# A change to a kernel

A Trainium2 kernel in Tile for eight cores. Each change is traced through the code before it is run; then its result is given, and at the end why.

## The inputs

From the reference program:

~~~python
D_MODEL = 2048
BATCH = 1
SEQ = 256
DEPTH = 1
GLA_HEADS = 4
GLA_DK = D_MODEL // (2 * GLA_HEADS)
GLA_DV = D_MODEL // GLA_HEADS
GLA_RANK = 16
GLA_TAU = 16.0
GLA_CHUNK = 64
FOX_HEADS = 8
FOX_DH = 128
FOX_BLOCK = 128
D_FF = 5632
CONV_W = 3
PLE_DIM = 256
LN_EPS = 1e-5
RMS_EPS = 1e-6
ALPHA = (2 * DEPTH) ** 0.25
BETA = (8 * DEPTH) ** -0.25
GLA_QK = GLA_HEADS * GLA_DK
GLA_V = GLA_HEADS * GLA_DV
FOX_W = FOX_HEADS * FOX_DH
SPLITS = (GLA_QK, GLA_QK, GLA_V, GLA_V, GLA_RANK,
          FOX_W, FOX_W, FOX_W, FOX_HEADS,
          D_MODEL, D_MODEL)
N_IN = sum(SPLITS)
kernel_name = "hybrid_gla_fox_gated_merge_deepnorm"
_drawn_inputs = setup_float32
def setup_float32(seed: int = 0) -> dict:
    key = jax.random.key(0)
    ks = jax.random.split(key, 24)
    f32 = jnp.float32
    def nrm(k, shape, scale):
        return jax.random.normal(k, shape, f32) * scale
    L = DEPTH
    return {
        "x": nrm(ks[0], (BATCH, SEQ, D_MODEL), 1.0),
        "p": nrm(ks[1], (DEPTH, BATCH, SEQ, PLE_DIM), 1.0),
        "w_in": nrm(ks[2], (L, D_MODEL, N_IN), D_MODEL ** -0.5),
        "w_gla_lr": nrm(ks[3], (L, GLA_RANK, GLA_QK), GLA_RANK ** -0.5),
        "b_gla_lr": nrm(ks[4], (L, GLA_QK), 0.1),
        "gla_norm_g": 1.0 + nrm(ks[5], (L, GLA_DV), 0.02),
        "b_forget": jax.random.uniform(ks[6], (L, FOX_HEADS), f32, 1.0, 5.0),
        "w_branch_gla": nrm(ks[7], (L, GLA_V, D_MODEL), GLA_V ** -0.5),
        "w_branch_fox": nrm(ks[8], (L, FOX_W, D_MODEL), FOX_W ** -0.5),
        "w_out": nrm(ks[9], (L, D_MODEL, D_MODEL), BETA * D_MODEL ** -0.5),
        "ln1_g": 1.0 + nrm(ks[10], (L, D_MODEL), 0.02),
        "ln1_b": nrm(ks[11], (L, D_MODEL), 0.02),
        "w_gate": nrm(ks[12], (L, D_MODEL, D_FF), D_MODEL ** -0.5),
        "w_up": nrm(ks[13], (L, D_MODEL, D_FF), D_MODEL ** -0.5),
        "conv_w": nrm(ks[14], (L, CONV_W, D_FF), CONV_W ** -0.5),
        "conv_b": nrm(ks[15], (L, D_FF), 0.02),
        "w_down": nrm(ks[16], (L, D_FF, D_MODEL), BETA * D_FF ** -0.5),
        "ln2_g": 1.0 + nrm(ks[17], (L, D_MODEL), 0.02),
        "ln2_b": nrm(ks[18], (L, D_MODEL), 0.02),
        "w_ple_gate": nrm(ks[19], (L, D_MODEL, D_MODEL), D_MODEL ** -0.5),
        "w_ple_proj": nrm(ks[20], (L, PLE_DIM, D_MODEL), BETA * PLE_DIM ** -0.5),
    }
def setup_float32(seed=0):
    import zlib
    import numpy as np
    out = dict(_drawn_inputs(seed))
    spreads = {}
    factors = {'w_gla_lr': 3.426,
     'b_gla_lr': 8.0,
     'gla_norm_g': 8.0,
     'ln1_g': 2.847,
     'ln1_b': 2.868,
     'conv_b': 8.0,
     'ln2_g': 2.95,
     'ln2_b': 2.962}
    for name, (base, spread) in spreads.items():
        noise = np.random.default_rng([zlib.crc32(name.encode()), seed]).standard_normal(out[name].shape)
        drawn = base * np.exp(spread * noise) if base else spread * noise
        out[name] = __import__('jax').numpy.asarray(drawn.astype(out[name].dtype))
    for name, factor in factors.items():
        out[name] = (out[name] * factor).astype(out[name].dtype)
    return out
def setup_inputs():
    return {k: jnp.asarray(v).astype(jnp.bfloat16) for k, v in setup_float32(0).items()}
~~~

## The kernel

This version passes the check below. Parts that the changes do not touch are left out, as marked.

~~~python
import numpy as np
from concourse import mybir, bass
BF = mybir.dt.bfloat16
F32 = mybir.dt.float32
ACTF = mybir.ActivationFunctionType
OP = mybir.AluOpType
ALPHA = 2.0 ** 0.25
ALL8 = ("core_a", "core_b", "hbm")
def input_shard_spec():
    last8 = (None, None, ALL8)
    vec8 = (None, ALL8)
    return {
        "w_gla_lr": (None, None, ("core_a", "core_b")),
        "b_gla_lr": (None, ("core_a", "core_b")),
        "gla_norm_g": (None, "hbm"),
        "w_branch_gla": last8,
        "w_branch_fox": last8,
        "w_out": last8,
        "ln1_g": vec8,
        "ln1_b": vec8,
        "w_gate": last8,
        "w_up": last8,
# ... lines 23 to 30 stand in the diff
def kernel(tc, ins, outs):
    nc = tc.nc
    PE, V, S, G, SP = nc.tensor, nc.vector, nc.scalar, nc.gpsimd, nc.sync
    groups = [list(range(8))]
    eye = np.eye(128, dtype=np.float32)
    tri = np.triu(np.ones((128, 128), np.float32))
    low = np.where(tri.T > 0, 0.0, -1e30).astype(np.float32)
    cst_np = np.concatenate([eye, tri, low], axis=1)
    pair_np = np.zeros((8, 8, 128), np.float32)
# ... lines 40 to 45 stand in the diff
    with tc.sbuf_pool(name="sb", bufs=1) as sb, tc.sbuf_pool(name="ar", bufs=1) as ar, \
            tc.psum_pool(name="ps", bufs=1) as pp, tc.manual_schedule():
# ... lines 48 to 54 stand in the diff
            base, size, used = regions[where]
            if new:
                used = 0
            n = int(np.prod(shape[1:])) * (2 if dt == BF else 4)
            n = (n + 31) // 32 * 32
            assert used + n <= size, (where, name, used, n, size)
            regions[where][2] = used + n
            return ar.tile(shape, dt, name=name, offset=base + used, tag=f"ar_{name}")
        def acc():
            return pp.tile([128, 512], F32, name="acc", tag="acc", bufs=4)
        def sm():
            return pp.tile([128, 512], F32, name="sm", tag="sm", bufs=2)
        def tpb():
            return pp.tile([128, 1024], BF, name="tpb", tag="tp", bufs=2)
        def xs(X):
            return slice(X * 128, (X + 1) * 128)
        H = range(2)
        SS8 = [T(f"SS8{X}", [8, 128], F32) for X in H]
        OF = [T(f"OF{X}", [128, 8, 128]) for X in H]
        OG = [T(f"OG{X}", [128, 8, 2, 128]) for X in H]
        MG = [T(f"MG{X}", [128, 8, 2, 128]) for X in H]
        XG = [T(f"XG{X}", [128, 8, 2, 128]) for X in H]
        X2G = XG
        LNS = [[T(f"LNS{n}{X}", [8, 256], F32) for X in H] for n in H]
# ... lines 79 to 82 left out
        with tc.collective(replica_groups=groups, shared_outs=shared, sems=30) as cc:
            sems = list(cc.sems)
            def send(dst, src, pat):
                s = sems.pop()
                inc = cc.remote_dma_broadcast_einops(dst, src, remote_sem=s, repeat=pat)
                cc.wait_inc(s, inc, acquire=[dst])
            S.preload_act_table_set("natural_log_exp_and_others")
            pid = SP.partition_id()
            vpid = V.partition_id()
            apid = S.partition_id()
            pair = pid >> 1
            sync = mybir.DependencyInfo(mybir.DependencyClass.Sync, mybir.DependencyReason.DATA)
            loads = []
            def load(dst, src, after=None, window=None):
                d = SP.dma_start(out=dst, in_=src)
                if after is not None:
                    tc.add_manual_dep(d.ins, after.ins.name, sync, reason="meter")
                elif window and len(loads) >= window:
                    tc.add_manual_dep(d.ins, loads[-window].ins.name, sync, reason="meter")
                loads.append(d)
                return d
            def kview(src):
                return src.rearrange("(j p) c -> p j c", p=128)
            def load_k(dst, src, parts=2, **kw):
                n = dst.shape[1] // parts
                for i in range(parts):
                    load(dst[:, i * n:(i + 1) * n], src[:, i * n:(i + 1) * n], **kw)
            cst = T("cst", [128, 384])
            G.dma_start(out=cst[:], in_=cst_d[:, :])
            xr = A("XR", "xr", [128, 2, 2048])
# ... lines 113 to 128 stand in the diff
            WGR = A("GR", "WGR", [128, 16, 256])
            WMA = A("MA", "WMA", [128, 16, 256])
# ... lines 131 to 151 stand in the diff
            ones = T("ones", [128, 128])
            V.memset(ones[:], 1.0)
            onesf = T("onesf", [128, 128], F32)
            V.memset(onesf[:], 1.0)
# ... lines 156 to 162 stand in the diff
            for t in H:
                V.memset(AT[t][:], 0.0)
            Uf = T("Uf", [128, 128], F32)
# ... lines 166 to 174 stand in the diff
            pT = T("pT", [128, 2, 256])
            xT = A("XT", "xT", [128, 16, 256])
            AX = T("AX", [128, 2, 256], F32)
            def x_transpose(X, h):
                t = tpb()
                for j in range(8):
                    c = (h * 8 + j) * 128
                    PE.transpose(t[:, j * 128:(j + 1) * 128], xr[:, X, c:c + 128], idb)
                V.tensor_copy(xT[:, h * 8:h * 8 + 8, xs(X)], t[:].rearrange("p (j t) -> p j t", j=8))
            def late_params():
                for nm, o in (("conv_w", crow[0:3, :]),):
                    S.dma_start(out=o, in_=ins[nm][0])
                S.dma_start(out=crow[3:4, :], in_=ins["conv_b"][:, :])
                S.dma_start(out=sel[:], in_=pair_d[:, bass.ds(apid * 128, 128)])
                S.dma_start(out=pr[:], in_=ins["p"][0, 0].rearrange("(t p) c -> p t c", p=128))
                S.dma_start(out=WPP[:], in_=ins["w_ple_proj"][0].rearrange("(j p) c -> p j c", p=128))
            def params_1():
                t = tpb()
                for h in H:
                    PE.transpose(t[:, h * 6:h * 6 + 6], prow[:, xs(h)], cst[0:6, 0:6])
                V.tensor_copy(PC[:], t[:, 0:12].rearrange("p (h c) -> p h c", h=2))
            def params_2():
                t = tpb()
                for j in range(5):
                    c = j * 128 if j < 4 else 576
                    PE.transpose(t[:, j * 4:j * 4 + 4], crow[:, c:c + 128], cst[0:4, 0:4])
                PE.transpose(t[64:128, 20:24], crow[:, 512:576], cst[0:4, 0:4])
                V.tensor_copy(CC[:, 0:5, :], t[:, 0:20].rearrange("p (h c) -> p h c", h=5))
                V.tensor_copy(CC[64:128, 5, :], t[64:128, 20:24])
                t = tpb()
                for h in H:
# ... lines 206 to 240 stand in the diff
                for d in H:
                    V.tensor_scalar(la[X][:, d, :], pu[:, xs(d)], PC[:, d, 0:1], -160.0, OP.add, OP.max)
                V.scalar_tensor_tensor(tb[X][:], la[X][:], -1.0, la[X][:], OP.mult, OP.min)
                S.activation(tb[X][:], tb[X][:], ACTF.Exp)
                S.activation(tb[X][:], tb[X][:], ACTF.Ln, bias=1.0)
                V.scalar_tensor_tensor(la[X][:], la[X][:], 0.0, tb[X][:], OP.min, OP.subtract)
                for d in H:
                    V.tensor_tensor_scan(B[:, d, xs(X)], onesf[:], la[X][:, d, :],
                                         0.0 if X == 0 else B[:, d, 127:128], OP.mult, OP.add)
                if X == 0:
                    V.tensor_scalar(BX[:, :, 0:1], B[:, :, 127:128], 1.0 / 16, None, OP.mult)
                    V.tensor_scalar(BX[:, :, 1:2], B[:, :, 127:128], -1.0 / 16, None, OP.mult)
            def decay_e(X):
                V.tensor_tensor(tb[X][:].rearrange("p d (g s) -> p (d g) s", s=16),
                                B[:, :, xs(X)].rearrange("p d (g s) -> p d g s", s=16),
                                B[:, :, xs(X)].rearrange("p d (g s) -> p d g s", s=16)[:, :, :, 7:8]
                                .to_broadcast([128, 2, 8, 16]), OP.subtract)
                S.activation(EQ[X][:], tb[X][:], ACTF.Exp, scale=1.0 / 16)
                for d in H:
# ... lines 260 to 276 stand in the diff
                V.tensor_scalar(nl[:], nl[:], -1.0, 0.0, OP.mult, OP.max)
                V.tensor_tensor(nl[:], nl[:], nt[:], OP.add)
                for X in H:
                    V.tensor_copy(NLb[:, X, :], nl[:, X:X + 1].to_broadcast([128, 128]))
            def proj(X, ws, name="acc"):
                p = acc()
                for i, (w, c) in enumerate(ws):
# ... lines 284 to 295 stand in the diff
                k = p[:, 256:512].rearrange("p (d t) -> p d t", d=2)
                V.scalar_tensor_tensor(QT[X][:], q, 1.0 / 16, EQ[X][:], OP.mult, OP.mult)
                S.copy(KS[X][:], k)
                if X == 1:
                    V.scalar_tensor_tensor(QX[:], q, 1.0 / 16, EX[1][:], OP.mult, OP.mult)
                else:
                    V.tensor_tensor(KX[:], k, EX[0][:], OP.mult)
                for d in H:
                    for h in H:
                        w = 64 * (h + 1)
                        o = KE[X][:, d, h * 4:h * 4 + 4, 0:w]
                        V.tensor_tensor(o, o, KS[X][:, d, 0:w].unsqueeze(1).to_broadcast([128, 4, w]), OP.mult)
            def fqk(X):
                p = proj(X, ((WF, 0), (WF, 1)))
                S.activation(FQ[:, X, :], p[:, 0:128], ACTF.Copy, scale=128.0 ** -0.5)
                S.copy(FK[:, X, :], p[:, 128:256])
            def sigmoid(out, src, tmp):
                V.tensor_scalar(tmp, src, -40.0, None, OP.max)
# ... lines 314 to 321 stand in the diff
                for c in H:
                    V.scalar_tensor_tensor(GS[X][:, c, :], p[:, xs(c)], PC[:, c, 1:2], GS[X][:, c, :], OP.mult, OP.mult)
            SG = [T(f"SG{X}", [128, 4, 128], F32) for X in H]
# ... lines 325 to 332 stand in the diff
            def fox_scores(X):
                w = 128 * (X + 1)
                ps = sm()
                PE.matmul(ps[:, 0:w], lhsT=FQ[:, X, :], rhs=FK[:].rearrange("p x t -> p (x t)")[:, 0:w], start=True, stop=False)
                PE.matmul(ps[:, 0:128], lhsT=NLb[:, 0, :], rhs=Uf[:], start=False, stop=False)
                if X == 1:
                    PE.matmul(ps[:, 128:256], lhsT=NLb[:, 0, :], rhs=onesf[:], start=False, stop=False)
                    PE.matmul(ps[:, 128:256], lhsT=NLb[:, 1, :], rhs=Uf[:], start=False, stop=False)
                PE.matmul(ps[:, X * 128:w], lhsT=idb, rhs=LOW, start=False, stop=True)
                V.tensor_reduce(mx[:, X:X + 1], ps[:, 0:w], mybir.AxisListType.X, OP.max, negate=True)
                S.activation(P[:, X, 0:w], ps[:, 0:w], ACTF.Exp, bias=mx[:, X:X + 1], accum_out=su[:, X:X + 1])
                V.reciprocal(su[:, X:X + 1], su[:, X:X + 1])
                V.tensor_scalar(P[:, X, 0:w], P[:, X, 0:w], su[:, X:X + 1], None, OP.mult)
            def fox_pt(X):
                t = tpb()
                for s in range(X + 1):
                    PE.transpose(t[:, xs(s)], P[:, X, xs(s)], idb)
                V.tensor_copy(PT[:, X:2 * X + 1, :], t[:, 0:128 * (X + 1)].rearrange("p (i t) -> p i t", i=X + 1))
            def fox_out(X):
                po = sm()
                for s in range(X + 1):
# ... lines 354 to 362 stand in the diff
                for g in range(8):
                    for d in H:
                        PE.matmul(pt[:, g * 16:g * 16 + 16], lhsT=KE[X][:, d, g, :],
                                  rhs=QT[X][:, d, g * 16:g * 16 + 16], start=(d == 0), stop=(d == 1))
                V.copy_predicated(AT[X][:], Ui[:], pt[:, 0:128])
                if X == 1:
                    px = sm()
                    for d in H:
                        PE.matmul(px[:, 0:128], lhsT=KX[:, d, :], rhs=QX[:, d, :], start=(d == 0), stop=(d == 1))
                    S.copy(AT[2][:], px[:, 0:128])
            def gla_o(X):
                pg = acc()
                for c in H:
                    if X == 1:
                        PE.matmul(pg[:, xs(c)], lhsT=VV[:, 0, xs(c)], rhs=AT[2][:], start=True, stop=False)
                    PE.matmul(pg[:, xs(c)], lhsT=VV[:, X, xs(c)], rhs=AT[X][:], start=(X == 0), stop=True)
                o = pg[:, 0:256].rearrange("p (c t) -> p c t", c=2)
                S.activation(sq[X][:], o, ACTF.Square)
                V.tensor_tensor(GO[X][:], o, GS[X][:], OP.mult)
            def gla_ss(X):
                pss = sm()
                for c in H:
                    PE.matmul(pss[0:1, 0:128], lhsT=ones[:, 0:1], rhs=sq[X][:, c, :], start=(c == 0), stop=(c == 1))
                V.tensor_copy(ssr[X][:], pss[0:1, 0:128])
                send(SS8[X][:], ssr[X][:], "R p f -> S (R p) f")
            def gla_norm(X):
                p8 = sm()
                PE.matmul(p8[:, 0:128], lhsT=sel[:], rhs=SS8[X][:], start=True, stop=True)
                S.activation(rs[X][:], p8[:, 0:128], ACTF.Ln, scale=1.0 / 512, bias=epsr[:, 0:1])
# ... lines 392 to 444 stand in the diff
            def branch(X):
                pf = acc()
                for c in H:
                    for r in range(8):
                        PE.matmul(pf[:, xs(c)], lhsT=WBF[:, r, xs(c)], rhs=OF[X][:, r, :], start=(r == 0), stop=(r == 7))
                V.tensor_tensor(t2[:], pf[:, 0:256].rearrange("p (c t) -> p c t", c=2), SG[X][:, 2:4, :], OP.mult)
                pg = acc()
                for c in H:
                    for k in range(16):
                        PE.matmul(pg[:, xs(c)], lhsT=WBG[:, k, xs(c)], rhs=OG[X][:, k // 2, k % 2, :],
                                  start=(k == 0), stop=(k == 15))
                V.tensor_tensor(t1[:], pg[:, 0:256].rearrange("p (c t) -> p c t", c=2), SG[X][:, 0:2, :], OP.mult)
                V.tensor_tensor(MS[:, X], t1[:], t2[:], OP.add)
                send(MG[X][:], MS[:, X], "R p c t -> S p R c t")
            Z = [A("MB", f"Z{X}", [128, 2, 128], F32, new=(X == 0)) for X in H]
            ZZ = [A("MB", f"ZZ{X}", [128, 2, 2, 128]) for X in H]
            X1 = [A("XT", f"X1{X}", [128, 2, 128]) for X in H]
            X2 = [T(f"X2{X}", [128, 2, 128]) for X in H]
            AXX = [A("MB", f"AXX{X}", [128, 2, 128], F32) for X in H]
            PPj = A("MB", "PPj", [128, 2, 256], F32)
            rows = [[A("XT", f"row{n}{X}", [1, 256], F32) for X in H] for n in H]
            def ln_z(X, psum, resid):
                V.tensor_tensor(Z[X][:], resid, psum[:, 0:256].rearrange("p (c t) -> p c t", c=2), OP.add)
                V.tensor_copy(ZZ[X][:, :, 0, :], Z[X][:])
                S.activation(ZZ[X][:, :, 1, :], Z[X][:], ACTF.Square)
            def ln_stats(n, X):
                st = sm()
                for c in H:
                    PE.matmul(st[0:1, 0:256], lhsT=ones[:, 0:1], rhs=ZZ[X][:, c].rearrange("p a t -> p (a t)"),
# ... lines 474 to 476 left out
            def ln_apply(n, X, out, dst):
                st = sm()
                PE.matmul(st[:, 0:256], lhsT=onesf[0:8, :], rhs=LNS[n][X][:], start=True, stop=True)
# ... lines 480 to 482 left out
                V.tensor_scalar(mu[:], st[:, 0:128], 1.0 / 2048, None, OP.mult)
                V.tensor_tensor(va[:], mu[:], mu[:], OP.mult)
                V.scalar_tensor_tensor(va[:], st[:, 128:256], 1.0 / 2048, va[:], OP.mult, OP.subtract)
                V.tensor_scalar(va[:], va[:], 0.0, None, OP.max)
                S.activation(va[:], va[:], ACTF.Ln, bias=epsr[:, 1:2])
                S.activation(va[:], va[:], ACTF.Exp, scale=-0.5)
                V.tensor_tensor(z[:], z[:], mu[:].unsqueeze(1).to_broadcast([128, 2, 128]), OP.subtract)
                V.tensor_tensor(z[:], z[:], va[:].unsqueeze(1).to_broadcast([128, 2, 128]), OP.mult)
                for c in H:
                    V.tensor_scalar(out[:, c, :], z[:, c, :], PC[:, c, 2 + 2 * n:3 + 2 * n], PC[:, c, 3 + 2 * n:4 + 2 * n],
                                    OP.mult, OP.add)
                send(dst[:], out[:], "R p c t -> S p R c t")
            po = [None, None]
            def out_mm(X, c):
                if c == 0:
                    po[X] = acc()
                for k in range(16):
                    PE.matmul(po[X][:, xs(c)], lhsT=WO[:, k, xs(c)], rhs=MG[X][:, k // 2, k % 2, :],
                              start=(k == 0), stop=(k == 15))
            def ple_proj():
                for X in H:
                    p = acc()
                    for j in H:
                        PE.matmul(p[:, 0:256], lhsT=pT[:, j, xs(X)], rhs=WPP[:, j, :], start=(j == 0), stop=(j == 1))
                    S.activation(PPj[:, X, :], p[:, 0:256], ACTF.Copy, scale=0.5)
            branch(0)
            branch(1)
            out_mm(0, 0)
            out_mm(0, 1)
            ln_z(0, po[0], AX[:, :, 0:128])
            out_mm(1, 0)
            ln_stats(0, 0)
            out_mm(1, 1)
            ln_z(1, po[1], AX[:, :, 128:256])
            ple_proj()
            ln_apply(0, 0, X1[0], XG[0])
            ln_stats(0, 1)
            GB = A("MA", "GB", [128, 6, 258], F32, new=True)
            V.memset(GB[:, :, 0:2], 0.0)
            def up_tile(X, col, i):
                p = acc()
                for k in range(16):
                    PE.matmul(p[:, 0:128], lhsT=WGA[i][:, k, col:col + 128], rhs=XG[X][:, k // 2, k % 2, :],
                              start=(k == 0), stop=(k == 15))
                return p
            def conv_h(X, j, ps, gp, up, h):
                c0 = 2 + X * 128
                S.copy(GB[ps, j, c0:c0 + 128], gp)
                y = T("y", [128, 128], F32, bufs=2)
                V.tensor_scalar(y[ps, :], GB[ps, j, c0 - 2:c0 + 126], CC[ps, j, 0:1], CC[ps, j, 3:4], OP.mult, OP.add)
# ... lines 533 to 547 stand in the diff
                u5 = A("GR", f"u5{X}", [128, 128], F32)
                u4 = A("GR", f"u4{X}", [128, 128], F32)
                S.copy(u5[hi, :], pu[lo, 0:128])
                S.copy(u4[lo, :], pu[hi, 0:128])
                S.copy(u4[hi, :], pm[lo, 0:128])
                h5 = T("h", [128, 128], BF, bufs=4)
                conv_h(X, 5, hi, pm[hi, 0:128], u5[hi, :], h5)
                send(HG[X][5][hi], h5[hi, :], "R p t -> S p R t")
                pg = up_tile(X, 256, 2)
                h4 = T("h", [128, 128], BF, bufs=4)
                conv_h(X, 4, full, pg[:, 0:128], u4[:], h4)
                send(HG[X][4], h4[:], "R p t -> S p R t")
            wd = ins["w_down"][0].rearrange("(r q) c -> q r c", q=704)
            WD = [A(n, f"WD{j}", [128, 8, 256], new=(w == 0))
# ... lines 562 to 574 stand in the diff
            for j in range(1, 4):
                up_full(0, j)
            up_rest(0)
            for X in H:
                V.tensor_scalar(AXX[X][:], X1[X][:], ALPHA, None, OP.mult)
            for j in range(4):
                up_full(1, j)
            up_rest(1)
            S.preload_act_table_set("natural_log_exp_and_others")
            def down(X, c, js):
                if c == 0 and js[0] == 0:
                    po[X] = acc()
                for j in js:
                    for r in range(8):
                        w, q = (WD[j], full) if j < 5 else (WDR, hi)
                        PE.matmul(po[X][:, xs(c)], lhsT=w[q, r, xs(c)], rhs=HG[X][j][q, r, :],
                                  start=(j == 0 and r == 0), stop=(j == 5 and r == 7))
            def ple(X):
                t = tpb()
                for c in H:
                    PE.transpose(t[:, xs(c)], X2[X][:, c, :], idb)
                xo = T("xo", [128, 256], F32, bufs=2)
                V.tensor_tensor(xo[:], t[:, 0:256], PPj[:, X, :], OP.add)
                p = acc()
                for k in range(16):
                    PE.matmul(p[:, 0:256], lhsT=X2G[X][:, k // 2, k % 2, :], rhs=WPL[:, k, :],
                              start=(k == 0), stop=(k == 15))
                sg = T("sg", [128, 256], F32, bufs=2)
                S.activation(sg[:], p[:, 0:256], ACTF.Tanh, scale=0.5)
                V.tensor_tensor(sg[:], sg[:], PPj[:, X, :], OP.mult)
                ov = T("ov", [128, 256], BF, bufs=2)
                V.tensor_tensor(ov[:], sg[:], xo[:], OP.add)
                og = OG[X][:].rearrange("p r c t -> p r (c t)")
                send(og, ov[:], "R p c -> S p R c")
                SP.dma_start(out=outs[0][0, xs(X), :], in_=OG[X][:].rearrange("p r c t -> p (r c t)"))
# ... lines 610 to 621 left out
            S.preload_act_table_set("exp_and_others")
            for X in H:
                ple(X)
~~~

## The check

Each version is built for the chip and then run in the instruction-level simulator with its race detector on. The run must end, and the outputs must be finite and agree with the reference within bounds. A version can fail by a data race, a semaphore race, a deadlock, NaN or inf, wrong values, a read of memory that it has not written, or a refusal by the build. The simulator fills memory that was never written with NaN and refuses most reads of bytes that still belong to an earlier tile. Tile gives a tile its slot at its first write; tiles of one tag take their slots in the order in which the code first writes them, while other ready work may be reordered; a deadlock over slots is found when the kernel is built. The race detector takes semaphore waits and drains, with what follows from them, as order. Queue order serves between TensorE's matmuls and transposes, except in the row-tile case below; on another engine it does not order a compute instruction's write after an earlier compute instruction's read, whatever the distance. It also counts as data races, when nothing orders them, two engines on one PSUM bank and 32-partition quadrant, reads included; two matmuls from different row tiles of one tiling mode into one bank and quadrant; and two Pool instructions in which different Q7 cores both read or both write the same 16 partitions, the cores being counted from each operand's start partition. A wait on an engine's compute instruction covers its earlier compute instructions. Most reads of SBUF or PSUM bytes last written under another tensor's name are refused, padding included.

## Change 1, to the kernel above

~~~diff
--- before.py
+++ after.py
@@ -23,8 +23,6 @@
         "conv_w": last8,
         "conv_b": vec8,
         "w_down": last8,
-        "ln2_g": vec8,
-        "ln2_b": vec8,
         "w_ple_gate": last8,
         "w_ple_proj": last8,
     }
@@ -40,6 +38,7 @@
     for k in range(8):
         for r in range(8):
             pair_np[k, r, :] = float(k // 2 == r // 2)
+    oh_d = nc.inline_tensor(np.eye(8, dtype=np.float32), "oh_np")
     cst_d = nc.inline_tensor(cst_np, "cst_np")
     pair_d = nc.inline_tensor(pair_np.reshape(8, 1024), "pair_np")
     w_in = ins["w_in"][0]
@@ -48,7 +47,7 @@
         def T(name, shape, dt=BF, bufs=None):
             return sb.tile(shape, dt, name=name, tag=name, bufs=bufs)
         regions = {}
-        for nm, b in (("VF", 13056), ("Q", 8192), ("K", 8192), ("F", 8192), ("GR", 8192), ("MA", 8192), ("MB", 8192),
+        for nm, b in (("VF", 12288), ("Q", 8192), ("K", 8192), ("F", 8192), ("GR", 8192), ("MA", 8192), ("MB", 8192),
                       ("XR", 8192), ("XT", 8192), ("G0", 16384), ("G1", 16384), ("G2", 12288)):
             regions[nm] = [sum(v[1] for v in regions.values()), b, 0]
         def A(where, name, shape, dt=BF, new=False):
@@ -113,16 +112,14 @@
             x_in = ins["x"][0]
             for h in H:
                 load(xr[:, 0, h * 1024:(h + 1) * 1024], x_in[0:128, h * 1024:(h + 1) * 1024])
-            WVF = A("VF", "WVF", [128, 16, 408])
-            for k in (0, 8):
-                ks = slice(k, k + 8)
-                load(WVF[:, ks, 0:256], kview(w_in[:, bass.ds(pid * 256 + 2048, 256)])[:, ks])
-                load(WVF[:, ks, 256:384], kview(w_in[:, bass.ds(pid * 128 + 8208, 128)])[:, ks])
-                load(WVF[:, ks, 384:400], kview(w_in[:, 6144:6160])[:, ks])
-                load(WVF[:, ks, 400:408], kview(w_in[:, 9232:9240])[:, ks])
-                if k == 0:
-                    for h in H:
-                        load(xr[:, 1, h * 1024:(h + 1) * 1024], x_in[128:256, h * 1024:(h + 1) * 1024])
+            WGF = T("WGF", [128, 16, 40])
+            V.memset(WGF[:, :, 16:32], 0.0)
+            load(WGF[:, :, 0:16], kview(w_in[:, 6144:6160]))
+            load(WGF[:, :, 32:40], kview(w_in[:, 9232:9240]))
+            for h in H:
+                load(xr[:, 1, h * 1024:(h + 1) * 1024], x_in[128:256, h * 1024:(h + 1) * 1024])
+            WV = A("VF", "WV", [128, 16, 256])
+            WFV = A("VF", "WFV", [128, 16, 128])
             WQ = A("Q", "WQ", [128, 16, 256])
             WK = A("K", "WK", [128, 16, 256])
             WF = A("F", "WF", [128, 16, 256])
@@ -131,21 +128,30 @@
             WMB = A("MB", "WMB", [128, 16, 256])
             load_k(WQ, kview(w_in[:, bass.ds(pair * 256, 256)]))
             load_k(WK, kview(w_in[:, bass.ds(pair * 256 + 1024, 256)]))
+            load_k(WV, kview(w_in[:, bass.ds(pid * 256 + 2048, 256)]))
             load_k(WF[:, :, 0:128], kview(w_in[:, bass.ds(pid * 128 + 6160, 128)]))
             load_k(WF[:, :, 128:256], kview(w_in[:, bass.ds(pid * 128 + 7184, 128)]))
+            load_k(WFV, kview(w_in[:, bass.ds(pid * 128 + 8208, 128)]))
             load_k(WGR, kview(w_in[:, bass.ds(pid * 256 + 4096, 256)]))
             load_k(WMA, kview(w_in[:, bass.ds(pid * 256 + 9240, 256)]))
             load_k(WMB, kview(w_in[:, bass.ds(pid * 256 + 11288, 256)]))
             WBF = T("WBF", [128, 8, 256])
-            load_k(WBF, kview(ins["w_branch_fox"][0]), 1)
-            WBG = A("XR", "WBG", [128, 16, 256], new=True)
+            load_k(WBF, kview(ins["w_branch_fox"][0]), 1, window=2)
+            gpid = G.partition_id()
             prow = T("prow", [6, 256])
             for i, nm in enumerate(["b_gla_lr", "gla_norm_g", "ln1_g", "ln1_b", "ln2_g", "ln2_b"]):
-                G.dma_start(out=prow[i:i + 1, :], in_=ins[nm][:, :])
-            bfr = T("bfr", [1, 8])
-            G.dma_start(out=bfr[:], in_=ins["b_forget"][:, :])
-            WLR = T("WLR", [16, 256])
-            G.dma_start(out=WLR[:], in_=ins["w_gla_lr"][0])
+                src = ins[nm][:, :] if i < 4 else ins[nm][:, bass.ds(gpid * 256, 256)]
+                G.dma_start(out=prow[i:i + 1, :], in_=src)
+                if i == 0:
+                    WLR = T("WLR", [16, 256])
+                    G.dma_start(out=WLR[:], in_=ins["w_gla_lr"][0])
+                    bfc = T("bfc", [40, 1], F32)
+                    G.dma_start(out=bfc[32:40, :], in_=ins["b_forget"].rearrange("o f -> f o"))
+                    oh = T("oh", [40, 1], F32)
+                    S.dma_start(out=oh[32:40, :], in_=oh_d[:, bass.ds(apid, 1)])
+            grow = T("grow", [32, 128])
+            G.dma_start(out=grow[0:16, :], in_=ins["ln2_g"][0].rearrange("(j p) -> j p", p=128))
+            G.dma_start(out=grow[16:32, :], in_=ins["ln2_b"][0].rearrange("(j p) -> j p", p=128))
             idb = cst[:, 0:128]
             U = cst[:, 128:256]
             LOW = cst[:, 256:384]
@@ -156,7 +162,7 @@
             epsr = T("epsr", [128, 2], F32)
             V.memset(epsr[:, 0:1], 1e-6)
             V.memset(epsr[:, 1:2], 1e-5)
-            KE = [A("G0", f"KE{t}", [128, 2, 8, 128]) for t in H]
+            KE = [A("G1", f"KE{t}", [128, 2, 8, 128]) for t in H]
             for t in H:
                 V.memset(KE[t][:, :, 0:4, 64:128], 0.0)
             AT = [T(f"AT{t}", [128, 128]) for t in range(3)]
@@ -166,9 +172,9 @@
             V.tensor_copy(Uf[:], U)
             Ui = T("Ui", [128, 128], mybir.dt.int32)
             V.tensor_copy(Ui[:], U)
-            crow = T("crow", [4, 704])
+            crow = A("G0", "crow", [4, 704])
             sel = T("sel", [8, 128], F32)
-            pr = T("pr", [128, 2, 256])
+            pr = A("G0", "pr", [128, 2, 256])
             WPP = T("WPP", [128, 2, 256])
             PC = T("PC", [128, 2, 6], F32)
             CC = T("CC", [128, 6, 4], F32)
@@ -206,35 +212,31 @@
                     for X in H:
                         PE.transpose(t[:, (h * 2 + X) * 128:(h * 2 + X + 1) * 128], pr[:, X, xs(h)], idb)
                 V.tensor_copy(pT[:], t[:, 0:512].rearrange("p (h t) -> p h t", h=2))
-            VV = A("G0", "VV", [128, 2, 256])
-            FV = A("G0", "FV", [128, 2, 128])
-            NLb = A("G0", "NLb", [128, 2, 128], F32)
-            GL = T("GL", [128, 2, 16])
-            FFs = T("FFs", [128, 2, 8], F32)
+            VV = A("G2", "VV", [128, 2, 256])
+            FV = A("G2", "FV", [128, 2, 128])
+            NLb = A("G2", "NLb", [128, 2, 128], F32)
+            FFT = T("FFT", [40, 256], F32)
             GLT = T("GLT", [16, 256])
-            pa = [None, None]
-            def a_mm(X, k0):
-                if k0 == 0:
-                    pa[X] = acc()
-                for k in range(k0, k0 + 8):
-                    PE.matmul(pa[X][:, 0:408], lhsT=xT[:, k, xs(X)], rhs=WVF[:, k, :], start=(k == 0), stop=False)
-                if k0 == 8:
-                    PE.matmul(pa[X][:, 400:408], lhsT=ones[0:1, :], rhs=bfr[:], start=False, stop=True)
-                    V.tensor_copy(GL[:, X, :], pa[X][:, 384:400])
-                    V.tensor_copy(FFs[:, X, :], pa[X][:, 400:408])
-                    S.copy(VV[:, X, :], pa[X][:, 0:256])
-                    S.copy(FV[:, X, :], pa[X][:, 256:384])
+            def low_rank():
+                p = sm()
+                for k in range(16):
+                    PE.matmul(p[0:40, 0:256], lhsT=WGF[:, k, :], rhs=xT[:, k, :], start=(k == 0), stop=(k == 15))
+                V.tensor_copy(GLT[:], p[0:16, 0:256])
+                V.tensor_scalar(FFT[32:40, :], p[32:40, 0:256], bfc[32:40, :], None, OP.add)
+            def values(w, n, out):
+                for X in H:
+                    p = acc()
+                    for k in range(16):
+                        PE.matmul(p[:, 0:n], lhsT=xT[:, k, xs(X)], rhs=w[:, k, :], start=(k == 0), stop=(k == 15))
+                    S.copy(out[:, X, :], p[:, 0:n])
             B = A("G1", "B", [128, 2, 256], F32)
-            EQ = [A("G1", f"EQ{X}", [128, 2, 128], F32) for X in H]
-            EX = [A("G1", f"EX{X}", [128, 2, 128], F32) for X in H]
-            la = [A("G1", f"la{X}", [128, 2, 128], F32) for X in H]
-            tb = [A("G1", f"tb{X}", [128, 2, 128], F32) for X in H]
+            la = [A("XR", f"la{X}", [128, 2, 128], F32, new=(X == 0)) for X in H]
+            tb = [A("XR", f"tb{X}", [128, 2, 128], F32) for X in H]
+            EQ = [A("XR", f"EQ{X}", [128, 2, 128], F32) for X in H]
+            EX = [A("XR", f"EX{X}", [128, 2, 128], F32) for X in H]
             BX = T("BX", [128, 2, 2], F32)
-            KD = [[A("G2", f"KD{d}{h}", [128, 4, 64 * (h + 1)], F32) for h in H] for d in H]
+            KD = [A("G1", f"KD{h}", [128, 4, 64 * (h + 1)], F32) for h in H]
             def decay_u(X):
-                t = tpb()
-                PE.transpose(t[0:16, 0:128], GL[:, X, :], idb)
-                V.tensor_copy(GLT[:, xs(X)], t[0:16, 0:128])
                 pu = sm()
                 for d in H:
                     PE.matmul(pu[:, xs(d)], lhsT=WLR[:, xs(d)], rhs=GLT[:, xs(X)], start=True, stop=True)
@@ -260,17 +262,20 @@
                     ref = B[:, d, xs(X)].rearrange("p (g s) -> p g s", s=16)[:, :, 7:8]
                     for h in H:
                         w = 64 * (h + 1)
-                        V.tensor_tensor(KD[d][h][:], ref[:, h * 4:h * 4 + 4].to_broadcast([128, 4, w]),
+                        V.tensor_tensor(KD[h][:], ref[:, h * 4:h * 4 + 4].to_broadcast([128, 4, w]),
                                         B[:, d, X * 128:X * 128 + w].unsqueeze(1).to_broadcast([128, 4, w]),
                                         OP.subtract)
-                        S.activation(KE[X][:, d, h * 4:h * 4 + 4, 0:w], KD[d][h][:], ACTF.Exp, scale=1.0 / 16)
+                        S.activation(KE[X][:, d, h * 4:h * 4 + 4, 0:w], KD[h][:], ACTF.Exp, scale=1.0 / 16)
                 for d in H:
                     S.activation(EX[X][:, d, :], B[:, d, xs(X)], ACTF.Exp, bias=BX[:, d, X:X + 1],
                                  scale=(2 * X - 1) / 16.0)
             nl = T("nl", [128, 2], F32)
             nt = T("nt", [128, 2], F32)
             def forget():
-                V.tensor_copy(nl[:].unsqueeze(2), FFs[:, :, bass.ds(vpid, 1)])
+                p = sm()
+                for X in H:
+                    PE.matmul(p[:, X:X + 1], lhsT=FFT[32:40, xs(X)], rhs=oh[32:40, :], start=True, stop=True)
+                V.tensor_copy(nl[:], p[:, 0:2])
                 V.scalar_tensor_tensor(nt[:], nl[:], -1.0, nl[:], OP.mult, OP.min)
                 S.activation(nt[:], nt[:], ACTF.Exp)
                 S.activation(nt[:], nt[:], ACTF.Ln, bias=1.0)
@@ -284,12 +289,12 @@
                     for k in range(16):
                         PE.matmul(p[:, xs(i)], lhsT=w[:, k, xs(c)], rhs=xT[:, k, xs(X)], start=(k == 0), stop=(k == 15))
                 return p
-            QT = [A("G2", f"QT{X}", [128, 2, 128]) for X in H]
-            QX = A("G2", "QX", [128, 2, 128])
-            KX = A("G2", "KX", [128, 2, 128])
-            KS = [A("G2", f"KS{X}", [128, 2, 128]) for X in H]
-            FQ = A("G1", "FQ", [128, 2, 128])
-            FK = A("G1", "FK", [128, 2, 128])
+            QT = [A("G1", f"QT{X}", [128, 2, 128]) for X in H]
+            QX = A("G1", "QX", [128, 2, 128])
+            KX = A("G1", "KX", [128, 2, 128])
+            KS = [A("G1", f"KS{X}", [128, 2, 128]) for X in H]
+            FQ = A("G2", "FQ", [128, 2, 128])
+            FK = A("G2", "FK", [128, 2, 128])
             def qk(X):
                 p = proj(X, ((WQ, 0), (WQ, 1), (WK, 0), (WK, 1)))
                 q = p[:, 0:256].rearrange("p (d t) -> p d t", d=2)
@@ -314,8 +319,8 @@
                 S.activation(tmp, tmp, ACTF.Exp, scale=-1.0)
                 S.activation(tmp, tmp, ACTF.Ln, bias=1.0)
                 S.activation(out, tmp, ACTF.Exp, scale=-1.0)
-            GS = [A("G0", f"GS{X}", [128, 2, 128], F32) for X in H]
-            GO = [A("G0", f"GO{X}", [128, 2, 128], F32) for X in H]
+            GS = [A("G2", f"GS{X}", [128, 2, 128], F32) for X in H]
+            GO = [A("G2", f"GO{X}", [128, 2, 128], F32) for X in H]
             def gate(X):
                 p = proj(X, ((WGR, 0), (WGR, 1)))
                 sigmoid(GS[X][:], p[:, 0:256].rearrange("p (c t) -> p c t", c=2), GO[X][:])
@@ -325,8 +330,8 @@
             def merge_gates(X):
                 p = proj(X, ((WMA, 0), (WMA, 1), (WMB, 0), (WMB, 1)))
                 sigmoid(SG[X][:], p[:].rearrange("p (c t) -> p c t", c=4), SG[X][:])
-            P = A("G1", "P", [128, 2, 256])
-            PT = A("G1", "PT", [128, 3, 128])
+            P = A("G2", "P", [128, 2, 256])
+            PT = A("G2", "PT", [128, 3, 128])
             mx = T("mx", [128, 2], F32)
             su = T("su", [128, 2], F32)
             FO = T("FO", [128, 2, 128])
@@ -354,9 +359,9 @@
                     PE.matmul(po[:, 0:128], lhsT=FV[:, s, :], rhs=PT[:, X + s, :], start=(s == 0), stop=(s == X))
                 V.tensor_copy(FO[:, X, :], po[:, 0:128])
                 send(OF[X][:], FO[:, X, :], "R p t -> S p R t")
-            sq = [A("G1", f"sq{X}", [128, 2, 128]) for X in H]
+            sq = [A("G2", f"sq{X}", [128, 2, 128]) for X in H]
             ssr = [T(f"ssr{X}", [1, 128], F32) for X in H]
-            rs = [A("G1", f"rs{X}", [128, 128], F32) for X in H]
+            rs = [A("G2", f"rs{X}", [128, 128], F32) for X in H]
             OGs = T("OGs", [128, 2, 2, 128])
             def gla_at(X):
                 pt = sm()
@@ -392,53 +397,56 @@
                 S.activation(rs[X][:], rs[X][:], ACTF.Exp, scale=-0.5)
                 V.tensor_tensor(OGs[:, X], GO[X][:], rs[X][:].unsqueeze(1).to_broadcast([128, 2, 128]), OP.mult)
                 send(OG[X][:], OGs[:, X], "R p c t -> S p R c t")
-            for h in H:
-                x_transpose(0, h)
+            for X in H:
+                for h in H:
+                    x_transpose(X, h)
+            params_1()
+            low_rank()
+            decay_u(0)
+            forget()
+            decay_u(1)
+            decay_e(0)
             late_params()
-            params_1()
-            a_mm(0, 0)
-            for h in H:
-                x_transpose(1, h)
-            a_mm(1, 0)
-            a_mm(0, 8)
-            decay_u(0)
-            a_mm(1, 8)
-            decay_u(1)
-            forget()
-            params_2()
-            decay_e(0)
-            V.tensor_scalar(AX[:], xT[:, bass.ds(vpid * 2, 2), :], ALPHA, None, OP.mult)
             qk(0)
             decay_e(1)
+            V.tensor_scalar(AX[:], xT[:, bass.ds(vpid * 2, 2), :], ALPHA, None, OP.mult)
             qk(1)
+            values(WV, 256, VV)
+            gla_at(0)
             fqk(0)
             fox_scores(0)
+            gla_at(1)
             fqk(1)
             fox_scores(1)
-            gla_at(0)
+            params_2()
+            values(WFV, 128, FV)
             fox_pt(0)
             gate(0)
             gla_o(0)
-            gla_at(1)
             fox_out(0)
             fox_pt(1)
             gate(1)
             gla_ss(0)
             gla_o(1)
             fox_out(1)
-            load_k(WBG, kview(ins["w_branch_gla"][0]))
+            WBG = A("XR", "WBG", [128, 16, 256], new=True)
+            load_k(WBG, kview(ins["w_branch_gla"][0]), window=2)
             WO = A("Q", "WO", [128, 16, 256], new=True)
-            load_k(WO, kview(ins["w_out"][0]))
+            load_k(WO, kview(ins["w_out"][0]), window=2)
+            WGA = []
+            def load_gu(i):
+                n = 256 if i < 2 else 192
+                WGA.append(A(f"G{i}", f"WG{i}", [128, 16, 2 * n], new=True))
+                for g, nm in enumerate(("w_up", "w_gate")):
+                    load_k(WGA[i][:, :, g * n:(g + 1) * n], kview(ins[nm][0][:, i * 256:i * 256 + n]), window=2)
+            load_gu(0)
+            load_gu(1)
             merge_gates(0)
             gla_ss(1)
             gla_norm(0)
             merge_gates(1)
             gla_norm(1)
-            WGA = [A(f"G{i}", f"WG{i}", [128, 16, 512 if i < 2 else 384], new=True) for i in range(3)]
-            for i in range(3):
-                n = 256 if i < 2 else 192
-                for g, nm in enumerate(("w_up", "w_gate")):
-                    load_k(WGA[i][:, :, g * n:(g + 1) * n], kview(ins[nm][0][:, i * 256:i * 256 + n]), window=3)
+            load_gu(2)
             MS = A("XT", "MS", [128, 2, 2, 128], new=True)
             t1 = A("XT", "t1", [128, 2, 128], F32)
             t2 = A("XT", "t2", [128, 2, 128], F32)
@@ -533,15 +541,16 @@
                 V.scalar_tensor_tensor(y[ps, :], GB[ps, j, c0 - 1:c0 + 127], CC[ps, j, 1:2], y[ps, :], OP.mult, OP.add)
                 V.scalar_tensor_tensor(y[ps, :], GB[ps, j, c0:c0 + 128], CC[ps, j, 2:3], y[ps, :], OP.mult, OP.add)
                 S.activation(y[ps, :], y[ps, :], ACTF.Gelu_apprx_tanh)
-                V.tensor_tensor(h[ps, :], y[ps, :], up, OP.mult)
+                return V.tensor_tensor(h[ps, :], y[ps, :], up, OP.mult)
             full, lo, hi = slice(0, 128), slice(0, 64), slice(64, 128)
             def up_full(X, j):
                 i, o = divmod(j, 2)
                 pu = up_tile(X, o * 128, i)
                 pg = up_tile(X, 256 + o * 128, i)
                 h = T("h", [128, 128], BF, bufs=4)
-                conv_h(X, j, full, pg[:, 0:128], pu[:, 0:128], h)
+                last = conv_h(X, j, full, pg[:, 0:128], pu[:, 0:128], h)
                 send(HG[X][j], h[:], "R p t -> S p R t")
+                return last
             def up_rest(X):
                 pu = up_tile(X, 0, 2)
                 pm = up_tile(X, 128, 2)
@@ -562,13 +571,15 @@
                   for j, (n, w) in enumerate((("VF", 0), ("VF", 1), ("VF", 2), ("F", 0), ("F", 1)))]
             WDR = A("GR", "WDR", [128, 8, 256], new=True)
             WPL = A("K", "WPL", [128, 16, 256], new=True)
+            S.preload_act_table_set("gelu_apprx_tanh_and_others")
+            gate_ins = up_full(0, 0)
+            for i in H:
+                load(WPL[:, i * 8:i * 8 + 8], kview(ins["w_ple_gate"][0])[:, i * 8:i * 8 + 8],
+                     after=gate_ins if i == 0 else None, window=2)
             for j in range(5):
                 c = j * 128 if j < 4 else 576
-                load(WD[j][:], wd[c:c + 128], window=3)
-            load(WDR[hi], wd[512:576], window=3)
-            load_k(WPL, kview(ins["w_ple_gate"][0]), window=3)
-            S.preload_act_table_set("gelu_apprx_tanh_and_others")
-            up_full(0, 0)
+                load(WD[j][:], wd[c:c + 128], window=2)
+            load(WDR[hi], wd[512:576], window=2)
             S.preload_act_table_set("natural_log_exp_and_others")
             ln_apply(0, 1, X1[1], XG[1])
             S.preload_act_table_set("gelu_apprx_tanh_and_others")
~~~

### Trace

1. The hunks in order.
 - `input_shard_spec`: `ln2_g` and `ln2_b` lose their sharding.
 - `oh_d`: an 8x8 identity in DRAM.
 - Region VF: 13056 to 12288 bytes.
 - Loads: `WVF` becomes `WGF` [128,16,40], `WV` and `WFV`. `bfr` becomes `bfc`, with new `oh`, `grow` and `gpid`.
 - Regions: `KE`, `KD`, `QT`, `QX`, `KX`, `KS` go to G1; `la`, `tb`, `EQ`, `EX` to XR; `VV`, `FV`, `NLb`, `FQ`, `FK`, `GS`, `GO`, `P`, `PT`, `sq`, `rs` to G2; `crow`, `pr` to G0.
 - Functions: `a_mm` becomes `low_rank` (tag sm) and `values` (tag acc). `decay_u` loses its transpose. `forget` gains two matmuls (tag sm). `KD` is shared over `d`.
 - Order: call order, `WBG` and `load_gu` placement, windows, and `gate_ins` metering of `WPL`.

2. Sharding. The kernel now takes `ins[nm][:, bass.ds(gpid * 256, 256)]` for rows 4 and 5 of `prow`. The other output-channel tensors use ("core_a","core_b","hbm"), and `pair = pid >> 1` matches the ("core_a","core_b") tensors, so core `pid` owns columns `pid*256`. Each slice is [1,256], the shape of one `prow` row, and `params_1` puts them in `PC` columns 4 and 5 as before. `grow` rows 0:16 and 16:32 are 2048 = 16 x 128 elements each. No printed line reads `grow`, and the unchanged left-out lines cannot name a new tile. It is harmless.

3. Region sums, since several look tight.
 - VF: 16·256·2 = 8192, plus 16·128·2 = 4096, is 12288, exact. `WD0..2` need 3·4096 = 12288.
 - G1: KE 2·4096 = 8192; B 2048 makes 10240; KD 1024 + 2048 makes 13312; QT 1024 makes 14336; QX and KX make 15360; KS 1024 makes 16384, exact.
 - XR: four pairs of 2·1024 = 8192, exact.
 - G2: VV 1024, FV 512, NLb 1024, FQ and FK 1024, GS 2048, GO 2048, P 1024, PT 768, sq 1024, rs 1024 make 11520, under 12288.
 - G0: 1408 + 1024 = 2432.
 The `assert used + n <= size` holds throughout. Outside the regions about 2592 bytes leave and about 2624 arrive, and VF shrinks by 768, so the footprint falls.

4. Does `la` overwrite `xr` too early? `la` is declared before the transposes are issued, but takes its slot at its first write, in `decay_u(0)`. The order is four `x_transpose` calls, `params_1`, `low_rank`, `decay_u(0)`. The last read of `xr` is `PE.transpose(..., xr[:, X, c:c + 128], idb)` for X=1, h=1, which precedes it, so the release wait points backwards. `la`, `tb`, `EQ` and `EX` are each fully written before being read; for example `tensor_scalar(la[X][:, d, :]...)` runs for both `d`. No stale bytes are read.

5. Are the later owners safe?
 - `WBG` over XR loads after `fox_out(1)`. EQ and EX are last read in `qk(1)`.
 - `load_gu(0)` over G0 follows `params_2`, the last reader of `crow` and `pr`.
 - `load_gu(1)` over G1 follows `gla_at(1)`, the last reader of KE, QT, KX and QX.
 - `load_gu(2)` over G2 follows `gla_norm(1)`, the last reader of `GO` and `rs`.
 - `WD` over VF follows both `values` calls.
 Every new load waits only on earlier instructions.

6. `low_rank`. Are all 40 stationary columns written? `WGF[:, :, 16:32]` by memset, 0:16 and 32:40 by loads: yes. For k = 0, 7, 15 the matmul writes `p[0:40, 0:256]`, with start only at 0 and stop at 15. One bank holds these 256 fp32 columns. `xT` is complete for both X. `GLT` reads partitions 0:16. `FFT[32:40, :]` adds `bfc[32:40, :]`, all three starting at 32, with only one tensor from PSUM. Partitions 40:64 of the bank are never read.

7. `bfc` and `oh`. `bfc` is F32 and the source bf16, so the DMA casts. The Trainium skill's DMA page allows a cast only on the GpSimd path, and the line is `G.dma_start(out=bfc[32:40, :], ...)`. `oh` is F32 to F32 on ACT, with no cast. `rearrange("o f -> f o")` gives [8,1], matching the destination.

8. `forget`. `lhsT=FFT[32:40, xs(X)]` is [8,128] and `rhs=oh[32:40, :]` is [8,1], both F32 at partition 32, so the row position is 32. `p[m, X]` = sum over k of FFT[32+k, X·128+m]·oh[k], which is head `apid`, the value formerly picked by `vpid`. The second `start=True` clears the bank's bits but not column 0's data, as the Trainium skill's PSUM page states, and nothing accumulates there afterwards.

9. Can that row tile meet another in one bank? `decay_u` has K=16 at partition 0, the same 32-row mode but row tile 0. The sm tiles run `low_rank`, `decay_u(0)`, `forget`, `decay_u(1)`. With two buffers, `forget` follows `low_rank` and `decay_u(1)` follows `decay_u(0)`, so banks differ. Even on reuse, the DVE reader stands between: `tensor_copy(nl[:], p[:, 0:2])` must finish before the release. There is no bank conflict.

10. Shared `KD[h]`. For d=0, V writes `KD[0]` and S reads it into KE; for d=1, V writes it again. That is a tracked write-after-read within one tile, so the second write gets a wait. It costs overlap only. The d index of `KE[X][:, d, ...]` still separates the results.

11. New call order, reads against writes. `decay_u` needs PC, WLR and GLT, all earlier. `decay_e(0)` needs B and BX from `decay_u(0)`. `qk(0)` needs EQ[0], EX[0] and KE[0]; `qk(1)` follows `decay_e(1)`. `gla_at(1)` needs KX and QX, both ready. `gla_o(0)` needs VV, from `values(WV, 256, VV)`; `fox_out(0)` needs FV, from `values(WFV, 128, FV)` before it. `gla_norm` needs `sel`, from `late_params` earlier. `fox_scores` needs NLb, from `forget`. AX is taken from `xT` before `MS` takes XT.

12. PSUM slots. `values` takes one acc per X, each freed by an `S.copy`. `gla_at(1)` holds `pt` and `px` in sm, with `pt` read by `copy_predicated` before `px` is first written. No call holds more than its tag's buffers.

13. Metering. `load(..., after=gate_ins)` makes SP wait for V's last multiply of `up_full(0, 0)`. That needs XG[0] and WG0, whose load and send stand earlier. All cores run the same order, so no core's SP wait holds back something that precedes it. `conv_h` and `up_full` now return that instruction, and the result's `.ins` is used as for the DMA results. The window form names `loads[-2]`, always earlier. The number of `send` calls against `sems=30` is unchanged.

14. Removed names: `GL`, `FFs`, `bfr`, `WVF` and `pa` have no reader left in the printed lines. The waits that went with `a_mm` belonged to tiles that went too.

15. Weighing. Nothing found fails. The riskiest new access is the fp32 matmul on partitions 32:40 in `forget`; it is closed by both operands starting at 32 and by `V.tensor_copy(nl[:], p[:, 0:2])` preceding any reuse of the bank. Next comes `la` over `xr`, closed by all transposes preceding `decay_u(0)`. The forecast is that the version passes, with some residual doubt about a builder check on the new DMA and matmul shapes.

Verdict before the run: it passes the check (chance of passing: 82 in 100).

### Result

The version passed the check.

## Why change 1 passed

A near version deadlocked:

~~~text
concourse.bass_interp.DeadlockException: Deadlock detected!
Tile WG2_879 (needed by I-888, InstDMACopy from kernel.py::96) is waiting for a slot of tag 'ar_WG2' of pool 'ar' (bufs=1); live tiles on the bytes of that tag's free slots: GO0_254, GO1_255.
If tiles on the same bytes must be live at the same time, give one of them other bytes, for example with offset= or a larger ring window.
Core 0, ins I-889, InstDMACopy from kernel.py::96 deadlocked waiting for instruction I-888, InstDMACopy from kernel.py::96 to start in instruction I-889
Core 0, ins I-890, InstDMACopy from kernel.py::96 deadlocked waiting for instruction I-888, InstDMACopy from kernel.py::96 to complete in instruction I-890
[cut]
~~~

From that version to this one:

~~~diff
--- before.py
+++ after.py
@@ -434,9 +434,12 @@
             WO = A("Q", "WO", [128, 16, 256], new=True)
             load_k(WO, kview(ins["w_out"][0]), window=2)
-            WGA = [A(f"G{i}", f"WG{i}", [128, 16, 512 if i < 2 else 384], new=True) for i in range(3)]
-            for i in range(3):
+            WGA = []
+            def load_gu(i):
                 n = 256 if i < 2 else 192
+                WGA.append(A(f"G{i}", f"WG{i}", [128, 16, 2 * n], new=True))
                 for g, nm in enumerate(("w_up", "w_gate")):
                     load_k(WGA[i][:, :, g * n:(g + 1) * n], kview(ins[nm][0][:, i * 256:i * 256 + n]), window=2)
+            load_gu(0)
+            load_gu(1)
             merge_gates(0)
             gla_ss(1)
@@ -444,4 +447,5 @@
             merge_gates(1)
             gla_norm(1)
+            load_gu(2)
             MS = A("XT", "MS", [128, 2, 2, 128], new=True)
             t1 = A("XT", "t1", [128, 2, 128], F32)
~~~

The tightest place is region G2, where `WG2` takes over the bytes of `GO`, `sq` and `rs`. A tile gets its slot at its first write, and the message shows that write waiting while earlier tiles on those bytes are live. `GO` is last read in `gla_norm`, by `V.tensor_tensor(OGs[:, X], GO[X][:], ...)`. The change issues `load_gu(2)` after `gla_norm(1)`, so every reader of `GO` stands earlier in the code and the load waits only backwards.

The near version loaded all three `WGA` tiles in one loop, before `merge_gates(0)` and both `gla_norm` calls. Its message names `WG2_879` waiting for a slot while `GO0_254` and `GO1_255` are live, with later SP loads stuck behind I-888. `GS` is not listed; its last reader, `gla_o(1)`, stood earlier.

Why `gla_norm` could not run meanwhile is not in the printed message. Likely its `rs` tiles were held behind the load: they lie on the bytes that `WG2` claims, and in the near version they are first written after it in the code. A blocked `send` does not explain `GO0`: `gla_norm(0)` needs only the send of `gla_ss(0)`, which stands before the load. `load_gu(0)` and `load_gu(1)` may stay early, because the readers of G0 and G1 end at `params_2` and `gla_at(1)`.

On a chip. No chip run of this version is shown, and a pass in the simulator leaves that open.

The trace in hindsight. The forecast was right. Step 5 decided it: "`load_gu(2)` over G2 follows `gla_norm(1)`, the last reader of `GO` and `rs`" is the line that the near run shows to matter. Step 15 ranked the `forget` matmul and `la` over `xr` as riskiest instead and left G2 out.

The sums in step 3 recount: G1 16384, G2 11520, XR 8192, about 2592 out and 2624 in. Step 2's claim on `grow` rests partly on left-out lines being unchanged; step 14 speaks of the printed lines only. The pass settles step 15's doubt about a builder check on the new DMA and matmul shapes.

To carry over. When a load into reused bytes is moved or tiles are moved into its region, find the last use, read or write, of every earlier tile there and check that it stands before the load in the code; one load placed ahead of such a use deadlocked here at the build.
